# A change to a kernel

A Trainium2 kernel in raw Bass. Each change is traced through the code before it is run; then its result is given, and at the end why.

## The inputs

From the reference program:

~~~python
D_MODEL = 1024
BATCH = 1
SEQ = 1024
DEPTH = 2
PLE_DIM = 256
MIX_WIDTH = D_MODEL
N_EVEN = (DEPTH + 1) // 2
N_ODD = DEPTH // 2
DEEPNORM_ALPHA = (2.0 * DEPTH) ** 0.25
DEEPNORM_BETA = (8.0 * DEPTH) ** -0.25
LN_EPS = 1e-5
RMS_EPS = 1e-6
DN_HEADS = 4
DN_DK = 128
DN_DV = 128
DN_WIDTH = DN_HEADS * DN_DV
DN_QKV = 2 * DN_HEADS * DN_DK + DN_WIDTH
DN_AB = 4 * DN_HEADS
DN_CONV = 5
DN_CHUNK = 64
RK_HEADS = 8
RK_HEAD = 64
RK_WIDTH = RK_HEADS * RK_HEAD
RK_DECAY_LORA = 64
RK_ICLR_LORA = 64
RK_SHIFT = 3 * RK_WIDTH + 2 * RK_DECAY_LORA + RK_ICLR_LORA
RK_GN_EPS = 64e-5
EVEN_SPLITS = [DN_QKV, DN_QKV + DN_AB, DN_QKV + DN_AB + DN_WIDTH, DN_QKV + DN_AB + DN_WIDTH + RK_SHIFT]
EVEN_IN = DN_QKV + DN_AB + DN_WIDTH + RK_SHIFT + RK_WIDTH
RK_SPLITS = [RK_WIDTH, 2 * RK_WIDTH, 3 * RK_WIDTH, 3 * RK_WIDTH + RK_DECAY_LORA, 3 * RK_WIDTH + 2 * RK_DECAY_LORA]
HY_WIDTH = MIX_WIDTH
HY_ORDER = 2
HY_SHORT = 3
HY_EMB = 33
HY_FILTER_WIDTH = 64
HY_TARGET = 1e-2
def setup_inputs(seed=0):
    out = dict(first_inputs(seed))
    for name, value in second_inputs(seed + 1).items():
        if name != "x":
            out[name + "_2"] = value
    return out
def setup_inputs(seed=0):
    import zlib
    import numpy as np
    out = dict(_drawn_inputs(seed))
    spreads = {}
    factors = {'dn_norm': 8.0,
     'rk_w2': 8.0,
     'rk_a0': 8.0,
     'rk_a2': 2.967,
     'rk_k_k': 8.0,
     'rk_k_a': 8.0,
     'rk_r_k': 4.063,
     'rk_ln_w': 8.0,
     'rk_ln_b': 8.0,
     'hy_conv_b': 8.0,
     'hy_ffn_w1': 5.451,
     'hy_ffn_b1': 8.0,
     'hy_ffn_w2': 5.875,
     'hy_ffn_b2': 8.0,
     'hy_ffn_w3': 5.767,
     'hy_ffn_b3': 8.0,
     'hy_ffn_freq': 8.0,
     'hy_ffn_out': 5.511,
     'hy_deltas': 8.0,
     'ple_norm': 4.399,
     'ada_b_2': 3.422,
     'norm1_gain_2': 8.0,
     'mla_q_a_gain_2': 8.0,
     'mla_w_q_b_2': 3.943,
     'mla_kv_a_gain_2': 8.0,
     'mla_q_gain_2': 8.0,
     'mla_k_gain_2': 8.0,
     'nsa_q_gain_2': 8.0,
     'nsa_kc_gain_2': 8.0,
     'nsa_ks_gain_2': 8.0,
     'nsa_kw_gain_2': 8.0,
     'cmp_pos_k_2': 8.0,
     'cmp_w1_k_2': 5.369,
     'cmp_w2_k_2': 5.106,
     'cmp_pos_v_2': 8.0,
     'norm2_gain_2': 8.0}
    for name, (base, spread) in spreads.items():
        noise = np.random.default_rng([zlib.crc32(name.encode()), seed]).standard_normal(out[name].shape)
        drawn = base * np.exp(spread * noise) if base else spread * noise
        out[name] = jnp.asarray(drawn.astype(out[name].dtype))
    for name, factor in factors.items():
        out[name] = (out[name] * factor).astype(out[name].dtype)
    return out
~~~

## The kernel

This version passes the check below. Parts that the changes do not touch are left out, as marked.

~~~python
from contextlib import ExitStack
import numpy as np
import concourse.bass as bass
from concourse import mybir
F32 = mybir.dt.float32
I32 = mybir.dt.int32
F32R = mybir.dt.float32r
BF16 = mybir.dt.bfloat16
ALU = mybir.AluOpType
ACT = mybir.ActivationFunctionType
AX = mybir.AxisListType
ds = bass.ds
T = 1024
D = 1024
P = 128
# ... lines 16 to 30 left out
    def sb(self, name, shape, dt=F32):
        return self.ctx.enter_context(self.nc.sbuf_tensor(f"{self.tag}_{name}", shape, dt))
# ... lines 33 to 38 left out
    def sem(self, name):
        self.sems.append(self.nc.alloc_semaphore(name=f"{self.tag}_{name}"))
        return self.sems[-1]
# ... lines 42 to 69 left out
    def __init__(self, eng, sem, base=0):
        self.eng, self.sem, self.base, self.n = eng, sem, base, 0
# ... lines 72 to 101 left out
        raw, hi, lo = (t[:, u, :, :].rearrange("p k m -> p (k m)") for t in (self.raw, self.hi, self.lo))
# ... lines 103 to 134 left out
        self.a, self.dst, self.lo, self.count = a, dst, lo, hi - lo
# ... lines 136 to 155 left out
        for lo, n in ((self.lo, self.count), (48 + 8 * self.part, 8)):
# ... lines 157 to 544 left out
def linear_conv(nc, tag, x, wt, nt, taps, w, dst, bias=False, silu=False, l2=None, shift=False,
# ... lines 546 to 549 left out
    with Stage(nc, tag) as st:
# ... lines 551 to 568 left out
        last = os if l2 else (y if silu else acc)
# ... lines 570 to 581 left out
        with nc.Block(no_gpsimd_drain=True) as block:
# ... lines 583 to 719 left out
            def _(pool):
                with pool.Fori(0, turns) as i:
                    extra.gpsimd_turn(pool, i)
                    for u in range(2):
                        pool.wait_ge(ready[u], per * i + per)
                        pool.dma_start(rows(dst, (2 * i + u) * P), last[:, u, :]).then_inc(stored[u], 16)
# ... lines 726 to 731 left out
def delta_net(nc, tag, qkv, ab, a_log, dt_bias, consts, dst):
# ... lines 733 to 736 left out
    with Stage(nc, tag) as st:
# ... lines 738 to 762 left out
        last = [P - 1, 0]
# ... lines 764 to 773 left out
        with nc.Block(no_gpsimd_drain=True) as block_:
# ... lines 775 to 789 left out
            def _(pool):
# ... lines 791 to 796 left out
                for i in range(-1, NCH + 1):
# ... lines 798 to 807 left out
                    for d in range(2):
# ... lines 809 to 812 left out
                        pool.tensor_copy(ends[d][c % 2][:, 0, :], b["eg"][:, :, last[d]]).then_inc(s["ends"], 1)
# ... lines 814 to 817 left out
                    for n, (lo, hi) in enumerate(((0, 3), (3, LV))):
# ... lines 819 to 826 left out
                        if n == 0:
                            for d in range(2):
# ... lines 829 to 836 left out
                                pool.tensor_copy(ends[d][c % 2][:, 1, :], b["dt"][:, :, last[d]]).then_inc(s["ends"], 1)
# ... lines 838 to 2009 left out
    before = [sum(rk[:j]) for j in range(NT + 1)]
# ... lines 2011 to 2226 left out
def hyena_project(nc, tag, x, fill, wt, w, dst, a, c, pm, inv_norm):
    NT, TAPS, HW = 24, 3, 64
    NU, PER_Q, FIRST = 32, 8, 6
    with Stage(nc, tag) as st:
# ... lines 2231 to 2253 left out
        cleared, plus, minus, added, nsum, nvec, nstored = (
            st.sem(n) for n in ("cleared", "plus", "minus", "added", "nsum", "nvec", "nstored"))
# ... lines 2256 to 2260 left out
        with nc.Block(no_gpsimd_drain=True) as block:
# ... lines 2262 to 2288 left out
            def _(pool):
# ... lines 2290 to 2293 left out
                def sums(j):
                    u = j % 2
                    own = total[j // PER_Q % 2]
                    if j % PER_Q == 0:
# ... lines 2298 to 2300 left out
                        pool.memset(own, 0.0).then_inc(cleared, 1)
# ... lines 2302 to 2306 left out
                    pool.wait_ge(cleared, j // PER_Q + 1)
# ... lines 2308 to 2526 left out
        self.eng, self.sem, self.n = eng, sem, 0
# ... lines 2528 to 2533 left out
def long_conv(nc, tag, v_tok, pm, inv_norm, skip, v_ch, x_ch, gate, tables, dst):
# ... lines 2535 to 2542 left out
    with Stage(nc, tag) as st:
# ... lines 2544 to 2557 left out
        with nc.Block(no_gpsimd_drain=True) as block:
            combined = []
            @block.vector
            def _(dve):
                t = Tally(dve, vec)
                tt = dve.tensor_tensor
                last = {}
# ... lines 2565 to 2569 left out
                def even(name):
                    ps_, other = taking(name)
                    t.wait(last.get("e_free", 0))
                    t(tt(e[:, 0, :, :], ps_[:, 0:2, :], other, ALU.add))
                    t(tt(e[:, 1, 0, :], ps_[:, 0, :], other[:, 0, :], ALU.subtract))
                    last["e"] = t(tt(e[:, 1, 1, :], other[:, 1, :], ps_[:, 1, :], ALU.subtract))
                    t.wait(last["e"])
                    dve.sem_inc(taken, 1)
                    dve.sem_inc(half_used, 1)
                def spectrum(name):
                    ps_, _ = taking(name)
                    t.wait(max(last["e"], last.get("h_free", 0)))
                    odd = ps_[:, :, :].rearrange("p (k c) f -> p k c f", c=2)
                    t(tt(hp[:, :, :, :], e[:, :, :, :], odd, ALU.add))
                    last["e_free"] = last["h"] = t(tt(hm[:, :, :, :], e[:, :, :, :], odd, ALU.subtract))
                    t.wait(last["h"])
                    dve.sem_inc(taken, 1)
                def signal(name):
                    i = name[0]
                    ps_, other = taking(name)
                    t.wait(last.get("o_free", 0))
# ... lines 2591 to 2596 left out
                    t.wait(last.get("z_free", 0))
                    a = t(tt(up[:, :, :, :], e[:, :, :, :], o[:, :, :, :], ALU.add))
                    b = last["e_free"] = t(tt(um[:, :, :, :], e[:, :, :, :], o[:, :, :, :], ALU.subtract))
# ... lines 2600 to 2636 left out
                    last["h_free"] = t(tt(zz[:, 3, 1, f, :], z3[0], z1[1], ALU.subtract))
                    t(tt(zz[:, 0, 1, f, :], z2[0], z2[1], ALU.subtract))
                    n = t(tt(zz[:, 2, 1, f, :], z2[0], z2[1], ALU.add))
                    last["o_free"] = last["z_free"] = n
# ... lines 2641 to 2830 left out
QB = T // P
NCMP = 63
# ... lines 2833 to 2857 left out
def projections(nc, tag, hn, a, c, mod, rope, outs):
# ... lines 2859 to 2882 left out
    with Stage(nc, tag) as st:
# ... lines 2884 to 2921 left out
        with nc.Block(no_gpsimd_drain=True) as block:
# ... lines 2923 to 2975 left out
            def _(pe):
                r = lambda t: t.bitcast(F32R)
                def total(out, w, done, first, last, rows_=slice(0, P), src=None):
                    src = sq if src is None else src
                    for h in range(2):
                        mm = pe.matmul(out[:, h, :], w, src[rows_, h * H2:(h + 1) * H2], start=first, stop=last)
# ... lines 2982 to 3333 left out
def nsa_attention(nc, tag, share, qn, ksw, vs, vw, sel, pct, vc, gates, c, dst):
# ... lines 3335 to 3359 left out
    with Stage(nc, tag) as st:
# ... lines 3361 to 3387 left out
        with nc.Block(no_gpsimd_drain=True) as block:
# ... lines 3389 to 3413 left out
            def _(pe):
# ... lines 3415 to 3466 left out
                def values(s):
# ... lines 3468 to 3471 left out
                    for n, (x, j) in enumerate(step):
                        first, last = j == (0, w0)[x], j == b
                        if first:
                            pe.wait_ge((sel_read, win_read)[x], u)
                        for r in range(4):
                            mm = pe.matmul(sums(x)[:, r, :], pt[:, s % 3, n, r * P:(r + 1) * P], v[x][:, j, g, :],
                                           start=(first and r == 0), stop=(last and r == 3))
# ... lines 3479 to 3497 left out
                for s in range(NS + 2):
                    if s < NS:
                        u, i, last, _ = flat[s]
# ... lines 3501 to 3503 left out
                        if last and u + 1 < NU:
# ... lines 3505 to 3514 left out
            def _(dve):
                def reduce(x):
                    u, p, blocks, last = x
# ... lines 3518 to 3529 left out
                    if last:
# ... lines 3531 to 3586 left out
                            normalise(u, 0, s - 1)
                        if s >= 1 and last_step[u] == s - 1:
                            normalise(u, 1, s - 1)
                    if s < NS:
                        for x in ahead[s][1]:
                            reduce(x)
            @block.scalar
            def _(act):
                def copy_maxima(u):
                    act.wait_ge(m_turned, u + 1)
                    if u >= 2:
                        act.wait_ge(st_done, last_step[u - 2] + 1)
                    act.activation(mt[:, u % 2, :], ps[0:32, 0, :], ACT.Copy).then_inc(m_copied, 1)
                def copy_back(u):
                    g, b, _, _, _ = units[u]
                    act.wait_ge(f_turned, u + 1)
                    act.activation(ob[g][:, :, b * P:(b + 1) * P], ps[:, 0, 0:2 * P].rearrange("p (h t) -> p h t", t=P),
                                   ACT.Copy).then_inc(f_copied, 1)
                copy_maxima(0)
                for s in range(NS + 2):
                    if s < NS:
                        u, i, last, step = flat[s]
                        act.wait_ge(st_done, s + 1)
                        act.wait_ge(pv_done, max(s - 2, 0))
                        act.activation(pt[:, s % 3, 0:len(step), :], pst[:, 2 * (s % 2):2 * (s % 2) + len(step), :], ACT.Exp,
                                       scale=SCALE_N).then_inc(expd, 1)
                        if last and u + 1 < NU:
                            copy_maxima(u + 1)
                    for u in range(NU):
                        if last_step[u] + 2 == s or (s == NS + 1 and last_step[u] + 2 > s):
                            copy_back(u)
def mla_plan():
    units = []
    for u in range(16):
        first = 4 * (u % 2)
        chunks = [(b, lo, min(lo + H2, (b + 1) * P)) for b in range(first, first + 4) for lo in range(0, (b + 1) * P, H2)]
        units.append((u // 2, first, chunks, list(range(first + 4))))
    return units
class AttentionShare:
    def __init__(self, nc):
        self.ctx = ExitStack()
        enter = self.ctx.enter_context
        self.room = enter(nc.sbuf_tensor("att_room", [P, 2, 16, 256], F32))
        self.ident, self.masks = enter(nc.sbuf_tensor("att_ident", [P, P], F32)), enter(nc.sbuf_tensor("att_masks", [P, 4, P], F32))
        self.identb = enter(nc.sbuf_tensor("att_identb", [P, P], BF16))
        self.maskb = enter(nc.sbuf_tensor("att_maskb", [P, 4, P], BF16))
        self.early_in = [nc.alloc_semaphore(name=f"att_early_in{h}") for h in range(2)]
        flat = self.room[:, :, :, :].rearrange("p m l c -> p (m l c)")
        self.q = flat[:, 0:4 * T].rearrange("p (h t) -> p h t", t=T)
        self.k = [flat[:, (4 + x) * T:(5 + x) * T] for x in range(2)]
    def load_queries(self, sp, q, k, qn, ksw, g, h, sem):
        cols = slice(h * H2, h * H2 + H2)
        heads = qn.rearrange("(h d) t -> d h t", d=64)
        for lo in (0, 64):
            sp.dma_start(q[lo:lo + 64, :, cols], heads[:, 4 * g:4 * g + 4, cols]).then_inc(sem, 16)
            for x in range(2):
                src = ksw[x * P + 64 * g:x * P + 64 * g + 64, cols]
                sp.dma_start(k[x][lo:lo + 64, cols], src).then_inc(sem, 16)
    def free(self):
        self.ctx.close()
def mla_select(nc, tag, share, ksw, qm, km, vm, c, dst, qn, gates, k_src, v_src, a, table, vc_dst, pct_dst, sel_dst):
    H, NP, N2, NV = 8, 8 * QB, 2 * NCMP, 18
    GROUP0, TAIL, FIRST, STRIDE = 7, 15, 19, 6
    block_at = lambda n, step: (n - step - FIRST) // STRIDE if n - step >= FIRST and (n - step - FIRST) % STRIDE == 0 \
        and (n - step - FIRST) // STRIDE < QB else None
    units = mla_plan()
    NU = len(units)
    steps = [(u, i, j) for u, unit in enumerate(units) for i, j in enumerate(unit[3])]
    NS = len(steps)
    last_step = [max(x for x in range(NS) if steps[x][0] == u) for u in range(NU)]
    first_col = lambda u, j: max(0, (j - units[u][1]) * P)
    ITEMS = [("chunk", u, i) for u in range(2) for i in range(len(units[u][2]))] + [("turn", 0, 0)]
    for u, i, _ in steps:
        if i == 1 and u + 1 < NU:
            ITEMS.append(("turn", u + 1, 0))
        if u + 2 < NU:
            ITEMS.append(("chunk", u + 2, i))
    item_no = {x: n for n, x in enumerate(ITEMS)}
    chunk_no = {x: n for n, x in enumerate(x for x in ITEMS if x[0] == "chunk")}
    side_of = [[] for _ in range(NS)]
# ... lines 3667 to 3673 stand in the diff
        mp, mx = st.sb("mp", [P, 4, 2]), st.sb("mx", [P, 3, 4])
        rs, ob = st.sb("rs", [64, H2]), st.sb("ob", [64, 2, H2])
        kg = [st.sb(f"kg{m}", [P, 2, T]) for m in range(2)]
        w1 = [share.room[:, m, :, :] for m in range(2)]
        w2 = [st.sb(f"w2{m}", [P, 2, 64]) for m in range(2)]
        pos = [st.sb(f"pos{m}", [P, 16]) for m in range(2)]
        pc, hid = st.sb("pc", [P, 4]), st.sb("hid", [P, 4, N2])
        av, ro, g, cs = st.sb("avg", [64, 64]), st.sb("rot", [64, 64]), st.sb("gain", [64, 1]), st.sb("cs", [64, 2, T])
        kc, sq, rt, ri, xn, xc, kn = (st.sb(n, [64, N2]) for n in ("kc", "sq", "r", "ri", "xn", "xc", "kn"))
        vo = st.sb("vo", [NCMP, 2, 64])
        ov = st.sb("ov", [NCMP, 16])
        cm, row, add = st.sb("cm", [P, QB, NCMP]), st.sb("row", [P, QB]), st.sb("add", [P, 2, QB, 16])
        gt = st.sb("gt", [P, QB, 24])
        qs = st.sb("qs", [64, 2, 8, P])
        e, pg = (st.sb(n, [P, 8, NCMP]) for n in ("e", "pg"))
        s = kg[1][:, 0, 0:8 * NCMP].rearrange("p (h n) -> p h n", n=NCMP)
        smx, ssm, sc, gn = (st.sb(n, [P, 8]) for n in ("smx", "ssm", "sc", "gn"))
        ssum, st_ = st.sb("ssum", [P, 2, NCMP]), st.sb("sumt", [NCMP, 2, P])
        imp, rep, top, sel = (st.sb(n, [P, 2, w]) for n, w in (("imp", 16), ("rep", 16), ("top", 8), ("sel", 16)))
        pts = kg[0][0:NCMP, 0, :].rearrange("n (h t) -> n h t", t=P)
        ps, pt_ps = st.ps("ps", [P, 3, H2]), st.ps("turned", [P, 2, H2])
        po, side = st.ps("po", [P, 2, H2]), st.ps("side", [P, H2])
        hidden = side[:, 0:4 * (N2 + 1)].rearrange("p (n c) -> p n c", c=N2 + 1)
        scores = side[:, :].rearrange("p (h c) -> p h c", c=64)
        pk, pn, pv = side[0:64, 0:N2], side[0:64, N2:2 * N2], side[0:NCMP, 256:384]
        pst = side[0:NCMP, 0:256].rearrange("p (g t) -> p g t", t=P)
        pi = side[:, 256:288]
        ppg = side[0:NCMP, :].rearrange("p (h t) -> p h t", t=P)
# ... lines 3702 to 3708 stand in the diff
            st.sem(n) for n in ("h_mm", "pos_out", "silu_done", "kv_mm", "v_out", "cvec", "sq_done", "summed", "rooted",
                                "turned", "by_sin", "vc_stored"))
        qs_in = st.sem2("qs_in")
        s_scored, vec, s_expd, sum_t, sum_c, imp_mm, pg_t, pg_c, pct_stored, sel_stored, pe_carried, dve_carried = (
            st.sem(n) for n in ("s_scored", "vec", "s_expd", "sum_t", "sum_c", "imp_mm", "pg_t", "pg_c", "pct_stored", "sel_stored",
                                "pe_carried", "dve_carried"))
        with nc.Block(no_gpsimd_drain=True) as block:
            @block.sync
            def _(sp):
                def head(h):
                    lo = 0
                    if h == 0:
                        sp.dma_start(q[0:96, 0, 0:H2], rows(qm, 0, 96)[:, 0:H2]).then_inc(first_in, 16)
                        sp.dma_start(k[0:96, 0, 0:H2], rows(km, 0, 96)[:, 0:H2]).then_inc(first_in, 16)
                        sp.dma_start(ident[:, :], c["ident"]).then_inc(const_in, 16)
                        sp.dma_start(masks[:, :, :], c["att_masks"]).then_inc(const_in, 16)
                        sp.wait_ge(first_in, 32)
                        lo = H2
                    sp.dma_start(q[0:96, h, lo:T], rows(qm, P * h, 96)[:, lo:T]).then_inc(head_in[h], 16)
                    sp.dma_start(k[0:96, h, lo:T], rows(km, P * h, 96)[:, lo:T]).then_inc(head_in[h], 16)
                    sp.dma_start(v[:, :, h, 0:64], vm.rearrange("(b p) c -> p b c", p=P)[:, :, 64 * h:64 * h + 64]).then_inc(head_in[h], 16)
                def weights(m):
                    src, name = (k_src, v_src)[m], "kv"[m]
                    by_group = src.rearrange("(g d) t -> d g t", g=2)
                    sp.dma_start(w1[m][:, :, :], a["cmp_w1_" + name]).then_inc(cmp_in, 16)
                    sp.dma_start(kg[m][0:64, :, :], by_group).then_inc(cmp_in, 16)
                    sp.dma_start(kg[m][64:128, :, 0:T - 1], by_group[:, :, 1:T]).then_inc(cmp_in, 16)
                    sp.dma_start(w2[m][:, :, :], a["cmp_w2_" + name]).then_inc(cmp_in, 16)
                    sp.dma_start(pos[m][:, :], a["cmp_pos_" + name]).then_inc(cmp_in, 16)
                head(0)
                sp.wait_ge(const_in, 32)
                head(1)
                weights(0)
                weights(1)
                for x, y in ((av[:, :], c["avg64"][0:64, 0:64]), (ro[:, :], c["rot_n"][0:64, 0:64]), (g[:, :], a["kc_gain"])):
                    sp.dma_start(x, y).then_inc(cmp_in, 16)
                for n in range(2):
                    sp.dma_start(cs[:, n, :], table[n][0:64]).then_inc(cmp_in, 16)
                for h in range(2, 4):
                    head(h)
                for x, y in ((ov[:, :], c["overlap"]), (cm[:, :, :], c["cmp_mask"]), (row[:, :], c["row_valid"]),
                             (add[:, :, :, :], c["imp_add"]), (gt[:, :, :], gates.rearrange("(b p) n -> p b n", p=P))):
                    sp.dma_start(x, y).then_inc(sel_in, 16)
                for h in range(4, 8):
                    head(h)
                for u in range(NU):
                    if u == 4:
                        sp.wait_ge(h_mm, 1)
                        for h in range(2):
                            share.load_queries(sp, share.q, share.k, qn, ksw, 0, h, share.early_in[h])
                    sp.wait_ge(normed, u + 1)
                    cols = slice(u % 2 * H2, u % 2 * H2 + H2)
                    sp.dma_start(rows(dst, 64 * units[u][0], 64)[:, cols], ob[:, u % 2, :]).then_inc(stored[u % 2], 16)
                for n in range(2):
                    sp.wait_ge(stored[n], 16 * (NU // 2))
            @block.gpsimd
            def _(pool):
                def queries(n):
                    if n >= 2:
# ... lines 3768 to 3779 stand in the diff
                pool.dma_start(vc_dst, vo[:, :, :]).then_inc(vc_stored, 16)
                for n in range(QB):
                    if n + 2 < QB:
                        queries(n + 2)
                    pool.wait_ge(vec, NV * (n + 1))
                    pool.dma_start(sel_dst[:, :, n:n + 1, :].rearrange("g p a n -> p (g a) n"), sel[:, :, :]).then_inc(sel_stored, 16)
                    pool.wait_ge(pg_c, 2 * n + 2)
                    pool.dma_start(pct_dst[:, n:n + 1].rearrange("g a n m -> n (g a) m"),
                                   pts[:, :, :].rearrange("n (g h) t -> n g (h t)", g=2)).then_inc(pct_stored, 16)
                pool.wait_ge(vc_stored, 16)
                pool.wait_ge(sel_stored, 16 * QB)
                pool.wait_ge(pct_stored, 16 * QB)
            @block.tensor
            def _(pe):
                def compress(n):
                    m, hh, part = n // 4, n // 2 % 2, n % 2
                    pe.wait_ge(cmp_in, 16 * 15)
                    out = hidden[:, 2 * m + hh, :]
                    for l in range(16):
                        if part == 0:
                            rhs, o_ = kg[m][:, :, 2 * l:2 * l + 16 * NCMP - 15:16], out[:, 0:N2]
                        else:
                            rhs, o_ = pos[m][:, l:l + 1], out[:, N2:N2 + 1]
                        mm = pe.matmul(o_, w1[m][:, l, hh * P:(hh + 1) * P], rhs, start=(l == 0), stop=(l == 15))
                    if n == 7:
                        mm.then_inc(h_mm, 1)
                def compress_tail(n):
                    if n == 0:
                        pe.wait_ge(silu_done, 4)
                        for hh in range(2):
                            pe.matmul(pk, w2[0][:, hh, :], hid[:, hh, :], start=(hh == 0), stop=(hh == 1))
                        for gg in range(2):
                            for hh in range(2):
                                mm = pe.matmul(pv[:, gg * 64:gg * 64 + 64], hid[:, 2 + hh, gg * NCMP:(gg + 1) * NCMP], w2[1][:, hh, :],
                                               start=(hh == 0), stop=(hh == 1))
                        mm.then_inc(kv_mm, 1)
                    elif n == 1:
                        pe.wait_ge(sq_done, 1)
                        pe.wait_ge(v_out, 1)
                        pe.matmul(pn, av[:, :], sq[:, :], start=True, stop=True).then_inc(summed, 1)
                    elif n == 3:
                        pe.wait_ge(cvec, 4)
                        pe.matmul(pn, ro[:, :], xn[:, :], start=True, stop=True).then_inc(turned, 1)
                def select(n):
                    b = block_at(n, 0)
                    if b is not None:
                        pe.wait_ge(qs_in[b % 2], 16 * (b // 2) + 16)
                        pe.wait_ge(cvec, 6)
                        pe.wait_ge(pg_c, 2 * b)
                        for r in range(8):
                            mm = pe.matmul(scores[:, r, 0:NCMP], qs[:, b % 2, r, :], kn[:, r // 4 * NCMP:(r // 4 + 1) * NCMP],
                                           start=True, stop=True)
                        mm.then_inc(s_scored, 1)
                    b = block_at(n, 2)
                    if b is not None:
                        pe.wait_ge(vec, NV * b + 10)
                        carry(pe, pe_carried)
                        for gg in range(2):
                            tr = pe.transpose(pst[:, gg, :], ssum[:, gg, :], ident[:, :])
                        tr.then_inc(sum_t, 1)
                    b = block_at(n, 3)
                    if b is not None:
                        pe.wait_ge(sum_c, b + 1)
                        for gg in range(2):
                            mm = pe.matmul(pi[:, 16 * gg:16 * gg + 16], st_[:, gg, :], ov[:, :], start=True, stop=True)
                        mm.then_inc(imp_mm, 1)
                    for half in range(2):
                        b = block_at(n, 4 + half)
                        if b is not None:
                            if half == 0:
                                pe.wait_ge(vec, NV * b + 11)
                            else:
                                pe.wait_ge(pg_c, 2 * b + 1)
                            for r in range(4):
                                tr = pe.transpose(ppg[:, r, :], pg[:, 4 * half + r, :], ident[:, :])
                            tr.then_inc(pg_t, 1)
                def ring_slot(x):
                    n = item_no[x]
                    if n >= 3:
                        kind, u, _ = ITEMS[n - 3]
                        if kind == "chunk":
                            pe.wait_ge(reduced, chunk_no[ITEMS[n - 3]] + 1)
                        else:
                            pe.wait_ge(m_copied, u + 1)
                    return ps[:, n % 3, :]
                def row_scores(x):
                    _, u, i = x
                    h, _, chunks, _ = units[u]
# ... lines 3868 to 3877 stand in the diff
                    mm.then_inc(scored, 1)
                def turn_maxima(u):
                    out = ring_slot(("turn", u, 0))
                    pe.wait_ge(made, NMADE)
                    pe.wait_ge(m_ready, u + 1)
                    for n in range(4):
                        mm = pe.matmul(out[96:97, n * P:(n + 1) * P], mx[:, u % 3, n:n + 1], negid[:, :], start=True, stop=True)
                    mm.then_inc(m_turned, 1)
                def turned_scores(x):
                    u, _, j = steps[x]
                    h, first, _, _ = units[u]
                    lo = first_col(u, j)
                    pe.wait_ge(ones_set, 2 * h + 2)
                    pe.wait_ge(expd, max(x - 1, 0))
                    pe.wait_ge(m_copied, u + 1)
                    out = pt_ps[:, x % 2, :]
                    mm = pe.matmul(out[:, lo:H2], k[:, h, j * P:(j + 1) * P], q[:, h, first * P + lo:first * P + H2], start=True, stop=j < first)
                    if j >= first:
                        mm = pe.matmul(out[:, lo:lo + P], identb[:, :], maskb[:, 2, :], start=False, stop=True)
                    mm.then_inc(st_done, 1)
                def values(x):
                    u, i, j = steps[x]
                    h, first, _, js = units[u]
                    lo = first_col(u, j)
                    if i == 0:
                        pe.wait_ge(head_in[h], 48)
                        pe.wait_ge(normed, max(u - 1, 0))
                    pe.wait_ge(expd, x + 1)
                    pe.matmul(po[:, u % 2, lo:H2], v[:, j, h, :], pt[:, x % 3, lo:H2], start=(i == 0), stop=(i == len(js) - 1)
                              ).then_inc(pv_done, 1)
                def beside(n):
                    if n < GROUP0 + 8:
                        compress(n - GROUP0)
                    elif TAIL <= n < FIRST:
                        compress_tail(n - TAIL)
                    else:
                        if n == FIRST:
                            pe.wait_ge(sel_in, 80)
                        select(n)
                for x in ITEMS[0:item_no[("turn", 0, 0)]]:
                    row_scores(x)
                turn_maxima(0)
                for x in range(NS + 1):
                    if x < NS:
                        u, i, _ = steps[x]
                        turned_scores(x)
                        if i == 1 and u + 1 < NU:
                            turn_maxima(u + 1)
                        if u + 2 < NU:
                            row_scores(("chunk", u + 2, i))
                        for n in side_of[x]:
                            beside(n)
                    if x >= 1:
                        values(x - 1)
            @block.vector
            def _(dve):
                wide = lambda t: t.unsqueeze(2).to_broadcast([P, 8, NCMP])
                by_block = lambda t, n, b: t[:, b:b + 1, :].to_broadcast([P, n, t.shape[2]])
                def compress_tail(n):
                    ch = Chain(dve, cvec, (0, 1, 2, 5)[n])
                    if n == 0:
                        dve.wait_ge(kv_mm, 1)
                        ch(dve.tensor_copy(kc[:, :], pk))
                        dve.tensor_copy(vo[:, :, :], pv.rearrange("p (g d) -> p g d", g=2)).then_inc(v_out, 1)
                    elif n == 1:
                        dve.wait_ge(summed, 1)
                        ch(dve.tensor_scalar(rt[:, :], pn, RMS_EPS, None, ALU.add))
                    elif n == 2:
                        dve.wait_ge(rooted, 1)
                        ch(dve.reciprocal(ri[:, :], rt[:, :]))
                        ch(dve.scalar_tensor_tensor(xn[:, :], kc[:, :], g[:, 0:1], ri[:, :], ALU.mult, ALU.mult))
                        at = cs[:, 0, 31:31 + 16 * NCMP - 15:16].unsqueeze(1).to_broadcast([64, 2, NCMP])
                        two = lambda t: t.rearrange("p (g n) -> p g n", g=2)
                        ch(dve.tensor_tensor(two(xc[:, :]), two(xn[:, :]), at, ALU.mult))
                    else:
                        dve.wait_ge(turned, 1)
                        at = cs[:, 1, 31:31 + 16 * NCMP - 15:16].unsqueeze(1).to_broadcast([64, 2, NCMP])
                        two = lambda t: t.rearrange("p (g n) -> p g n", g=2)
                        dve.tensor_tensor(two(kn[:, :]), two(pn), at, ALU.mult).then_inc(by_sin, 1)
                        dve.wait_ge(by_sin, 1)
                        ch(dve.tensor_tensor(kn[:, :], kn[:, :], xc[:, :], ALU.add))
                def select(n):
                    b = block_at(n, 0)
                    if b is not None:
                        ch = Chain(dve, vec, NV * b)
                        dve.wait_ge(s_scored, b + 1)
                        dve.wait_ge(s_expd, b)
                        ch(dve.tensor_tensor(s[:, :, :], scores[:, :, 0:NCMP], by_block(cm, 8, b), ALU.add))
                        ch(dve.tensor_reduce(smx[:, :], s[:, :, :], AX.X, ALU.max))
                        ch(dve.tensor_tensor(s[:, :, :], s[:, :, :], wide(smx[:, :]), ALU.subtract))
                    b = block_at(n, 1)
                    if b is not None:
                        ch = Chain(dve, vec, NV * b + 3)
                        dve.wait_ge(s_expd, b + 1)
                        dve.wait_ge(sum_t, b)
                        dve.wait_ge(pg_t, 2 * b)
                        ch(dve.tensor_reduce(ssm[:, :], e[:, :, :], AX.X, ALU.add))
                        ch(dve.reciprocal(sc[:, :], ssm[:, :]))
                        ch(dve.tensor_scalar(sc[:, :], sc[:, :], row[:, b:b + 1], None, ALU.mult))
                        ch(dve.tensor_tensor(e[:, :, :], e[:, :, :], wide(sc[:, :]), ALU.mult))
                        ch(dve.tensor_reduce(ssum[:, :, :], e[:, :, :].rearrange("p (g r) n -> p g n r", g=2), AX.X, ALU.add))
                        ch(dve.tensor_copy(gn[:, :], gt[:, b:b + 1, 0:24:3].rearrange("p a n -> p (a n)")))
                        ch(dve.tensor_tensor(pg[:, :, :], e[:, :, :], wide(gn[:, :]), ALU.mult))
                    b = block_at(n, 3)
                    if b is not None:
                        ch = Chain(dve, vec, NV * b + 10)
                        dve.wait_ge(imp_mm, b + 1)
                        ch(dve.tensor_tensor(imp[:, :, :], pi.rearrange("p (g n) -> p g n", g=2),
                                             by_block(add[:, 0, :, :], 2, b), ALU.add))
                    b = block_at(n, 4)
                    if b is not None:
                        ch = Chain(dve, vec, NV * b + 11)
                        dve.wait_ge(sel_stored, 16 * b)
                        ch(dve.tensor_tensor(imp[:, :, :], imp[:, :, :], by_block(add[:, 1, :, :], 2, b), ALU.add))
                        for gg in range(2):
                            carry(dve, dve_carried)
                            ch(dve.max(top[:, gg, :], imp[:, gg, :]))
                            carry(dve, dve_carried)
                            ch(dve.match_replace(rep[:, gg, :], top[:, gg, :], imp[:, gg, :], -3e38))
                        ch(dve.tensor_tensor(sel[:, :, :], rep[:, :, :], imp[:, :, :], ALU.is_equal))
                        ch(dve.tensor_scalar(sel[:, :, :], sel[:, :, :], NEG, None, ALU.mult))
                def reduce(x):
                    _, u, i = x
                    _, first, chunks, _ = units[u]
                    b, lo, hi = chunks[i]
                    n = item_no[x]
                    dve.wait_ge(scored, chunk_no[x] + 1)
                    last = i == len(chunks) - 1
                    if first == 0:
                        if i == 0 and u >= 3:
                            dve.wait_ge(m_turned, u - 2)
                        op = dve.tensor_reduce(mx[:, u % 3, b:b + 1], ps[:, n % 3, 0:hi - lo], AX.X, ALU.max).then_inc(reduced, 1)
                        if last:
                            dve.wait_ge(reduced, chunk_no[x] + 1)
                            dve.sem_inc(m_ready, 1)
                    else:
                        dve.tensor_reduce(mp[:, b - first, lo // H2:lo // H2 + 1], ps[:, n % 3, 0:hi - lo], AX.X, ALU.max).then_inc(reduced, 1)
                        if last:
                            dve.wait_ge(reduced, chunk_no[x] + 1)
                            if u >= 3:
                                dve.wait_ge(m_turned, u - 2)
                            dve.tensor_reduce(mx[:, u % 3, :], mp[:, :, :], AX.X, ALU.max).then_inc(m_ready, 1)
                            dve.wait_ge(m_ready, u + 1)
                def normalise(u, part):
                    if part < 2:
                        half = slice(256 * part, 256 * part + 256)
                        dve.wait_ge(pv_done, last_step[u] + 1)
                        dve.wait_ge(normed, u)
                        dve.reciprocal(rs[:, half], po[64:P, u % 2, half]).then_inc(inv, 1)
                    else:
                        dve.wait_ge(inv, 2 * u + 2)
                        if u >= 2:
                            dve.wait_ge(stored[u % 2], 16 * (u // 2))
                        dve.tensor_tensor(ob[:, u % 2, :], po[0:64, u % 2, :], rs[:, :], ALU.mult).then_inc(normed, 1)
                def beside(n):
                    if n == GROUP0 + 7:
                        dve.wait_ge(h_mm, 1)
                        dve.tensor_copy(pc[:, :], hidden[:, :, N2:N2 + 1].rearrange("p n c -> p (n c)")).then_inc(pos_out, 1)
                        dve.wait_ge(cmp_in, 16 * 15)
                    elif TAIL <= n < FIRST:
                        compress_tail(n - TAIL)
                    elif n >= FIRST:
# ... lines 4040 to 4045 stand in the diff
                dve.tensor_scalar(negid[:, :], ident[:, :], -1.0, None, ALU.mult).then_inc(made, 1)
                for x in ITEMS[0:item_no[("turn", 0, 0)]]:
                    reduce(x)
                for x in range(NS):
                    u, i, _ = steps[x]
                    if u + 2 < NU:
                        reduce(("chunk", u + 2, i))
                    if u >= 1 and 1 <= i <= 3:
                        normalise(u - 1, i - 1)
                    for n in side_of[x]:
                        beside(n)
                for part in range(3):
                    normalise(NU - 1, part)
            @block.scalar
            def _(act):
                def select(n):
                    b = block_at(n, 0)
                    if b is not None:
                        act.wait_ge(vec, NV * b + 3)
                        act.activation(e[:, :, :], s[:, :, :], ACT.Exp, scale=SCALE_N).then_inc(s_expd, 1)
                    b = block_at(n, 2)
                    if b is not None:
                        act.wait_ge(sum_t, b + 1)
                        act.wait_ge(imp_mm, b)
                        act.activation(st_[:, :, :], pst, ACT.Copy).then_inc(sum_c, 1)
                    for half in range(2):
                        b = block_at(n, 4 + half)
                        if b is not None:
                            act.wait_ge(pg_t, 2 * b + half + 1)
                            act.wait_ge(pct_stored, 16 * b)
                            act.activation(pts[:, 4 * half:4 * half + 4, :], ppg, ACT.Copy).then_inc(pg_c, 1)
                def copy_maxima(u):
                    act.wait_ge(m_turned, u + 1)
                    first = units[u][1] * P
                    act.activation(q[96:97, units[u][0], first:first + H2], ps[96:97, item_no[("turn", u, 0)] % 3, :], ACT.Copy
                                   ).then_inc(m_copied, 1)
                def beside(n):
                    if n == GROUP0 + 7:
                        for i in range(4):
                            act.wait_ge(pos_out, 1)
                            act.activation(hid[:, i, :], hidden[:, i, 0:N2], ACT.Silu, bias=pc[:, i:i + 1]).then_inc(silu_done, 1)
                    elif n == TAIL:
                        act.wait_ge(cvec, 1)
                        act.activation(sq[:, :], kc[:, :], ACT.Square).then_inc(sq_done, 1)
                    elif n == TAIL + 1:
                        act.wait_ge(cvec, 2)
                        act.activation(rt[:, :], rt[:, :], ACT.Sqrt).then_inc(rooted, 1)
                    elif n >= FIRST:
                        select(n)
                copy_maxima(0)
                for x in range(NS):
                    u, i, j = steps[x]
                    lo = first_col(u, j)
                    act.wait_ge(st_done, x + 1)
                    act.wait_ge(pv_done, max(x - 2, 0))
                    act.activation(pt[:, x % 3, lo:H2], pt_ps[:, x % 2, lo:H2], ACT.Exp, scale=SCALE_M).then_inc(expd, 1)
                    if i == 1 and u + 1 < NU:
                        copy_maxima(u + 1)
                    for n in side_of[x]:
                        beside(n)
def closing(nc, tag, o_mla, o_nsa, merge, h, x2, low, out, a, c, mod):
    SLOTS = [("mg", n) for n in range(16)] + [("wo", n) for n in range(8)]
    for part in range(2):
        SLOTS += [("gu", 22 * part + n) for n in range(22)] + [("dn", 8 * part + n) for n in range(8)]
    NS = len(SLOTS)
    at = {x: s for s, x in enumerate(SLOTS)}
    deep = lambda s: {"mg": 4, "wo": 8, "gu": 8, "dn": 11}[SLOTS[s][0]]
    gus = lambda s: sum(kind == "gu" for kind, _ in SLOTS[0:s])
    G_WO, G_SH, G_DN, G_N2 = 0, 8, 16, 24
    with Stage(nc, tag) as st:
        raw = st.sb("w", [P, 16, P])
        w_hi, w_lo = st.sb("w_hi", [P, 2, 11, P]), st.sb("w_lo", [P, 2, 11, P])
        x_hi, x_lo = st.sb("x_hi", [P, 8, T]), st.sb("x_lo", [P, 8, T])
        (o_raw, f_hi), f_lo = st.sb2("f_hi", [P, 11, T]), st.sb("f_lo", [P, 11, T])
        side, ya, yb = (st.sb(n, [P, 2, T]) for n in ("side", "ya", "yb"))
        cols = st.sb("cols", [P, 32])
        avg, one, bias = st.sb("avg", [P, P]), st.sb("one", [P, 1]), st.sb("bias", [P, 2])
        rinv = side[:, 1, :]
        taps = ya[:, 1, :].rearrange("p (k m) -> p k m", k=8)
        pp = st.ps("product", [P, 2, 2, H2])
# ... lines 4126 to 4599 left out
            hi = st.sb("hi", [P, KT, T])
# ... lines 4601 to 4623 left out
        WO, PL, PG = range(0, 8), range(8, 16), range(16, 24)
# ... lines 4625 to 4862 left out
~~~

## The check

Each version is built for the chip and then run in the instruction-level simulator with its race detector on. The run must end, and the outputs must be finite and agree with the reference within bounds. A version can fail by a data race, a semaphore race, a deadlock, NaN or inf, wrong values, a read of memory that it has not written, or a refusal by the build. The simulator fills memory that was never written with NaN and refuses most reads of bytes that still belong to an earlier tile.

## Change 1, to the kernel above

~~~diff
--- before.py
+++ after.py
@@ -3667,7 +3667,7 @@
     for n in range(GROUP0, NP + 3):
         side_of[15 + (n - GROUP0) * 13 // 10].append(n)
     with Stage(nc, tag) as st:
-        q, k = st.sb("q", [97, H, T]), st.sb("k", [97, H, T])
+        q, k = st.sb("q", [P, H, T]), st.sb("k", [P, H, T])
         v = st.sb("v", [P, QB, H, P])
         ident, masks, identb, maskb, negid = share.ident, share.masks, share.identb, share.maskb, st.sb("negid", [P, P])
         pt = st.sb("pt", [P, 3, H2])
@@ -3702,7 +3702,7 @@
         const_in, cmp_in, sel_in, made, ones_set, scored, reduced, m_ready, m_turned, m_copied, st_done, expd, pv_done, inv, normed = (
             st.sem(n) for n in ("const_in", "cmp_in", "sel_in", "made", "ones_set", "scored", "reduced", "m_ready", "m_turned",
                                 "m_copied", "st_done", "expd", "pv_done", "inv", "normed"))
-        first_in = st.sem("first_in")
+        first_in, cleared = st.sem("first_in"), st.sem("cleared")
         head_in, stored = [st.sem(f"head_in{h}") for h in range(H)], st.sem2("stored")
         NMADE = 3
         h_mm, pos_out, silu_done, kv_mm, v_out, cvec, sq_done, summed, rooted, turned, by_sin, vc_stored = (
@@ -3768,12 +3768,13 @@
                         pool.wait_ge(s_scored, n - 1)
                     src = qn.rearrange("(h d) t -> d h t", d=64)[:, :, n * P:(n + 1) * P]
                     pool.dma_start(qs[:, n % 2, :, :], src).then_inc(qs_in[n % 2], 16)
+                pool.wait_ge(cleared, 2 * H)
                 for h in range(H):
                     if h:
                         pool.wait_ge(ones_set, 2 * h)
+                    pool.memset(v[:, :, h, 64:P], 1.0).then_inc(ones_set, 1)
+                    pool.wait_ge(ones_set, 2 * h + 1)
                     pool.memset(k[96:97, h, :], 1.0).then_inc(ones_set, 1)
-                    pool.wait_ge(ones_set, 2 * h + 1)
-                    pool.memset(v[:, :, h, 64:P], 1.0).then_inc(ones_set, 1)
                 queries(0)
                 queries(1)
                 pool.wait_ge(v_out, 1)
@@ -3868,10 +3869,11 @@
                     b, lo, hi = chunks[i]
                     out = ring_slot(x)
                     pe.wait_ge(first_in, 32)
+                    pe.wait_ge(cleared, 2 * H)
                     if u:
                         pe.wait_ge(head_in[h], 48)
                     last = hi == (b + 1) * P
-                    mm = pe.matmul(out[:, 0:hi - lo], q[0:96, h, b * P:(b + 1) * P], k[0:96, h, lo:hi], start=True, stop=not last)
+                    mm = pe.matmul(out[:, 0:hi - lo], q[:, h, b * P:(b + 1) * P], k[:, h, lo:hi], start=True, stop=not last)
                     if last:
                         pe.wait_ge(made, NMADE)
                         mm = pe.matmul(out[:, hi - lo - P:hi - lo], identb[:, :], maskb[:, 0, :], start=False, stop=True)
@@ -4040,6 +4042,9 @@
                         if n == FIRST:
                             dve.wait_ge(sel_in, 80)
                         select(n)
+                for h in range(H):
+                    dve.memset(q[96:P, h, :], 0.0).then_inc(cleared, 1)
+                    dve.memset(k[96:P, h, :], 0.0).then_inc(cleared, 1)
                 dve.wait_ge(const_in, 32)
                 dve.tensor_copy(identb[:, :], ident[:, :]).then_inc(made, 1)
                 dve.tensor_copy(maskb[:, :, :], masks[:, :, :]).then_inc(made, 1)
~~~

### Trace

1. Hunks in order.
 - `q` and `k` grow from 97 to 128 partitions, still [., 8, 1024] fp32.
 - A semaphore `cleared` is added.
 - Pool waits for `cleared` at 2 * H = 16. For each head it now sets v's ones first and k row 96 second.
 - `row_scores` on PE waits for `cleared` 16 and multiplies all partitions of `q` and `k`, not rows 0:96.
 - DVE starts with 16 memsets to 0.0 on rows 96:128 of `q` and `k`, two per head.

2. Space and legality. A tensor's bytes are per partition: 8 * 1024 * 4 = 32768 for each of q and k, before and after, so nothing grows. The DVE memsets start at partition 96 and cover 32 partitions in SBUF. The matmul contracts over 128 rows into the same columns of `ps[:, n % 3, :]`, at most 512 fp32, one bank. Nothing here invites a refusal.

3. Are rows 97 to 127 initialised before they are read? `dve.memset(q[96:P, h, :], 0.0)` and its k twin write them, giving `cleared` 1 to 16 from one in-order engine. PE reads after `pe.wait_ge(cleared, 2 * H)`. `turned_scores` reads `k[:, h, ...]` and `q[:, h, ...]`, now 128 rows, and it follows the first `row_scores` on PE. No unwritten bytes remain. The loads write only `q[0:96, ...]` and `k[0:96, ...]`, disjoint from the memsets.

4. Can the start deadlock? DVE's memsets wait for nothing and stand before `dve.wait_ge(const_in, 32)`. Pool and PE then get 16. Pool's head 0 gives ones_set 1 (v), waits for 1, then gives 2 (k). Head 1 waits for 2 and gives 3 and 4; head 7 ends at 16. `turned_scores` waits for 2h + 2, that is 2, 4, ..., 16, which still covers both memsets of head h. Counts are reachable and each is met by one engine's increments.

5. Does q row 96 spoil the row scores? It must be zero while chunks of unit u read it. ACT's `copy_maxima(u)` writes `q[96:97, units[u][0], first:first + H2]` after `m_turned` u + 1.
 - Unit 0 has 4 chunks at columns 0:512; unit 1 has 8 at 512:1024. Both groups run before turn 0.
 - Chunks of unit 2 run in unit 0's steps i = 0..3, and turn 2 at unit 1's i = 1.
 - At the end, chunks of unit 15 run in unit 13's 8 steps, and turn 15 in unit 14.
 Turn u always follows every chunk of u on PE, and matmuls complete in program order, as the Trainium skill's TensorE page says. ACT writes u's columns only afterwards, and the other unit of that head reads the other 512 columns. This place is ordered, and row 96 of q is 0.0 at each row score.

6. Who writes k row 96, and is that ordered with the new read? The operand was `k[0:96, h, lo:hi]`; now it is `k[:, h, lo:hi]`, which includes row 96. Pool runs `pool.memset(k[96:97, h, :], 1.0).then_inc(ones_set, 1)`. For head 0, Pool passes `cleared` 16, sets v, waits for ones_set 1, and writes k[96, 0, 0:1024]. PE, for ("chunk", 0, 0), waits only for `first_in` 32 and `cleared` 16, then reads k[0:128, 0, 0:128]. `ring_slot` adds no wait for n < 3. Neither side waits for the other: Pool has no PE semaphore before that write, and `row_scores` has no wait on `ones_set`.

7. Could another wait order it in a later head? Chunks of unit 2 (head 1) are issued in unit 0's steps, after `turned_scores` waited for ones_set 2 * 0 + 2 = 2. Writing k row 96 of head 1 is increment 4. The wait on `head_in[1]` 48 concerns sync-queue loads of other rows. For head 7, unit 14's chunks run in unit 12 after ones_set 14, while the write is increment 16. By the waits on `ones_set` each head is one pair short, and the pair is open for heads 1 and 7 as for head 0.

8. Does it change values? With q row 96 at 0.0, k row 96 as 0.0 or 1.0 adds zero, so the scores stay the same. The fault is an unordered write against a read, not a number.

9. Remaining places. Pool's k write against the DVE zeroing of row 96 is ordered by `pool.wait_ge(cleared, 2 * H)`. The v ones at columns 64:128 miss the v loads at 0:64, and PE reads v after `turned_scores` waited for 2h + 2. The swap of the two Pool memsets harms no waiter.

10. Weighing: one fault stands, and no semaphore path closes it on any schedule. The race detector is expected to report Pool's memset of `k[96:97, 0, :]` against PE's first row-score matmul reading `k[:, 0, ...]`. No hang, NaN or wrong value competes with it.

Verdict before the run: it fails with a data race (chance of passing: 5 in 100).

### Result

The version failed with a data race.

~~~text
RaceCondition: Single-core race (core 0)
WRITE(mla_k) without proper synchronization with prior op READ(mla_k) which is PE instruction #18967, but this WRITE is only synchronized with PE instructions through #18966.
Prior Instruction I-34148 :  PE Matmult wait:S[mla_cleared]>=16 out=[dt.float32@mla_ps_set:[[1536, 128], [1, 128]]] in=[dt.float32@mla_k_set:[[8192, 128], [1, 128]], dt.float32@mla_q_set:[[8192, 128], [1, 128]]] start_tensor_calc=True stop_tensor_calc=False tile_size=(128, 128) tile_position=(0, 0) 
Current Instruction I-34064 :  PL Memset wait:S[mla_ones_set]>=1 out=[dt.float32@mla_k_set+786432:[[8192, 1], [1, 1024]]] mode=Const constant=1065353216  update:S[mla_ones_set]++1
~~~

## Trying a fix

Step 6 found this: PE #18967 (I-34148) reads `mla_k` after only `mla_cleared` 16; Pool's I-34064 writes offset 786432 = 96 * 8192, head 0's row 96. The repair must order them per head, as step 7 requires; `row_scores` is the one reader lacking that wait.

~~~diff
--- before.py
+++ after.py
@@ -3871,4 +3871,5 @@
                     pe.wait_ge(first_in, 32)
                     pe.wait_ge(cleared, 2 * H)
+                    pe.wait_ge(ones_set, 2 * h + 2)
                     if u:
                         pe.wait_ge(head_in[h], 48)
~~~

Increment 2 * h + 2 of `ones_set` is head h's k memset, so each row-score read now follows it; q row 96 is still 0.0, so scores keep their values. Pool waits only for `cleared` and its own `ones_set` counts here, all reachable without PE, so no cycle arises. Increment 2 * h + 3 follows Pool's wait for 2 * h + 2, so no semaphore race is added. The remaining risk is a second fault hidden by this report. Chance of passing: 93 in 100.

The patched version passed the check.

The run confirms that the wait closes the reported race and that no second fault shows; the patched version was not run on a chip. The patch cures the fault for the check and keeps the whole change. The cause's "after only `mla_cleared` 16" is false: PE also waits for `first_in` 32. A row score now also follows v's ones; k's memset first and a wait for 2h + 1 would avoid that, not run.

## Why change 1 failed

The deciding rule comes from the message: a write needs proper synchronization with an earlier read of the same bytes on another engine; here that is a semaphore path from the read to the write, or one from the write to the read. Before the change, row scores stopped at row 95, and only `turned_scores`, behind its `ones_set` wait, read row 96. By the code a chip's values would not suffer (not run): q row 96 is 0.0 during the row scores, and `turned_scores` still waits.

On a chip. Only the checker objects to this; by the code and the pages no harm to the result on a chip follows (not run).

The trace in hindsight. The forecast before the first run was right. Steps 6 and 7 decided it; step 10 named the pair that the message prints. The first result confirms the pair for head 0; the same pair for heads 1 and 7 follows from the code but was not reported by a run. The patched version passed with the wait set for every head, and its values agree with the reference, which bears out step 8 for the ordered case only.

To carry over. When a matmul operand is widened to more partitions, list every engine that writes the added rows and check that each write is ordered with the matmul: either the matmul waits for the write, or, as with ACT's `copy_maxima` on q row 96, the write waits for the matmul. The check asks for this even where the other operand is zero there, although the values do not depend on it.
